# A change to a kernel

A Trainium2 kernel in Tile for eight cores. Each change is traced through the code before it is run; then its result is given, and at the end why.

## The inputs

From the reference program:

~~~python
D_MODEL = 1024
BATCH = 1
SEQ = 512
DEPTH = 2
HEAD_DIM = 64
ROPE_THETA = 10000.0
RMS_EPS = 1e-6
Q_BLOCK = 128
NEG_INF = -1e30
FORCE = 1e30
POOL_WINDOWS = (2, 4, 8, 16)
POOL_GROUPS = len(POOL_WINDOWS)
POOL_GROUP_DIM = D_MODEL // 16
POOL_DIM = POOL_GROUPS * POOL_GROUP_DIM
POOL_MAXW = max(POOL_WINDOWS)
NSA_HEADS = D_MODEL // 128
NSA_KV_GROUPS = 2
NSA_HPG = NSA_HEADS // NSA_KV_GROUPS
NSA_DIM = NSA_HEADS * HEAD_DIM
NSA_KV_DIM = NSA_KV_GROUPS * HEAD_DIM
CMP_BLOCK = 32
CMP_STRIDE = 16
CMP_HIDDEN = 256
SEL_BLOCK = 64
SEL_COUNT = 16
WINDOW = 512
MOBA_HEADS = 4
MOBA_DIM = MOBA_HEADS * HEAD_DIM
MOBA_BLOCK = 256
MOBA_TOPK = 3
D_FF = ((8 * D_MODEL + 3 * 256 - 1) // (3 * 256)) * 256
IN_SIZES = (POOL_DIM, NSA_DIM, 6 * NSA_KV_DIM, 3 * NSA_HEADS, 3 * MOBA_DIM, 3 * D_MODEL)
IN_COLS = sum(IN_SIZES)
kernel_name = "hybrid_pool_nsa_moba_block"
_drawn_inputs = setup_float32
def setup_float32(seed: int = 0) -> dict:
    key = jax.random.key(0)
    ks = jax.random.split(key, 20)
    f32 = jnp.float32
    def nrm(k, shape, s):
        return jax.random.normal(k, shape, f32) * s
    return {
        "x": nrm(ks[0], (BATCH, SEQ, D_MODEL), 1.0),
        "attn_norm": 1.0 + nrm(ks[1], (DEPTH, D_MODEL), 0.05),
        "w_in": nrm(ks[2], (DEPTH, D_MODEL, IN_COLS), D_MODEL ** -0.5),
        "b_in": nrm(ks[3], (DEPTH, IN_COLS), 0.02),
        "pool_w": nrm(ks[4], (DEPTH, POOL_GROUPS, POOL_GROUP_DIM, POOL_GROUP_DIM), POOL_GROUP_DIM ** -0.5),
        "pool_scale": 1.0 + nrm(ks[5], (DEPTH, POOL_DIM), 0.05),
        "cmp_pos": nrm(ks[6], (DEPTH, 2, CMP_BLOCK, HEAD_DIM), 0.1),
        "cmp_w1": nrm(ks[7], (DEPTH, 2, CMP_BLOCK * HEAD_DIM, CMP_HIDDEN), (CMP_BLOCK * HEAD_DIM) ** -0.5),
        "cmp_b1": nrm(ks[8], (DEPTH, 2, CMP_HIDDEN), 0.02),
        "cmp_w2": nrm(ks[9], (DEPTH, 2, CMP_HIDDEN, HEAD_DIM), CMP_HIDDEN ** -0.5),
        "cmp_b2": nrm(ks[10], (DEPTH, 2, HEAD_DIM), 0.02),
        "w_br_pool": nrm(ks[11], (DEPTH, POOL_DIM, D_MODEL), POOL_DIM ** -0.5),
        "w_br_nsa": nrm(ks[12], (DEPTH, NSA_DIM, D_MODEL), NSA_DIM ** -0.5),
        "w_br_moba": nrm(ks[13], (DEPTH, MOBA_DIM, D_MODEL), MOBA_DIM ** -0.5),
        "w_out": nrm(ks[14], (DEPTH, D_MODEL, D_MODEL), D_MODEL ** -0.5),
        "ffn_norm": 1.0 + nrm(ks[15], (DEPTH, D_MODEL), 0.05),
        "w_gate": nrm(ks[16], (DEPTH, D_MODEL, D_FF), D_MODEL ** -0.5),
        "w_up": nrm(ks[17], (DEPTH, D_MODEL, D_FF), D_MODEL ** -0.5),
        "w_down": nrm(ks[18], (DEPTH, D_FF, D_MODEL), D_FF ** -0.5),
        "final_norm": 1.0 + nrm(ks[19], (D_MODEL,), 0.05),
    }
def setup_float32(seed=0):
    import zlib
    import numpy as np
    out = dict(_drawn_inputs(seed))
    spreads = {}
    factors = {'cmp_pos': 2.688, 'cmp_b1': 8.0, 'cmp_b2': 7.329}
    for name, (base, spread) in spreads.items():
        noise = np.random.default_rng([zlib.crc32(name.encode()), seed]).standard_normal(out[name].shape)
        drawn = base * np.exp(spread * noise) if base else spread * noise
        out[name] = __import__('jax').numpy.asarray(drawn.astype(out[name].dtype))
    for name, factor in factors.items():
        out[name] = (out[name] * factor).astype(out[name].dtype)
    return out
def setup_inputs():
    return {k: jnp.asarray(v).astype(jnp.bfloat16) for k, v in setup_float32(0).items()}
~~~

## The kernel

This version passes the check below. Parts that the changes do not touch are left out, as marked.

~~~python
import numpy as np
import ml_dtypes
import concourse.bass as bass
import concourse.tile as tile
from concourse import mybir
BF = mybir.dt.bfloat16
F32 = mybir.dt.float32
ACT = mybir.ActivationFunctionType
ALU = mybir.AluOpType
AX = mybir.AxisListType
GROUPS = [list(range(8))]
S = 512
H = 256
D = 1024
FF = (128, 128, 96)
NEG = -1e30
EPS = 1e-6
C8 = ("core_a", "core_b", "hbm")
def input_shard_spec():
    return {
        "pool_w": (None, ("core_a", "core_b"), None, "hbm"),
        "pool_scale": (None, C8),
        "cmp_pos": (None, "core_b", None, None),
        "cmp_w1": (None, "core_b", None, "hbm"),
        "cmp_b1": (None, "core_b", "hbm"),
        "cmp_w2": (None, "core_b", "hbm", None),
        "cmp_b2": (None, "core_b", None),
        "w_br_pool": (None, None, C8),
        "w_br_nsa": (None, None, C8),
        "w_br_moba": (None, None, C8),
        "w_out": (None, None, C8),
        "ffn_norm": (None, C8),
# ... lines 33 to 38 stand in the diff
    return [4 + c, 24 + m, 16 + g, 28 + m, 20 + g, 12 + 2 * b + g, 18 + g, m, 22 + g, 32 + m]
def _tables():
    bf = ml_dtypes.bfloat16
    q = np.arange(128)
    ident = np.eye(128, dtype=np.float32)
    causal = np.where(q[None, :] <= q[:, None], 0.0, NEG)
    tok = np.arange(S).reshape(4, 128)
# ... lines 46 to 48 left out
    valid = (q >= 31).astype(np.float32).reshape(128, 1)
    inv = (10000.0 ** (-np.arange(0, 64, 2, dtype=np.float32) / 64.0)).astype(np.float32)
    ang = np.arange(S, dtype=np.float32)[:, None] * inv[None, :]
# ... lines 52 to 57 left out
    static = np.concatenate([ident, causal, cmpmask, base, valid, valid], 1).astype(np.float32).astype(bf)
    per_core = []
    for c in range(8):
# ... lines 61 to 72 left out
        hot = np.zeros((128, 16), np.float32)
        for i, row in enumerate(_bias_rows(c)):
            if i < 9:
                hot[row, i] = 1.0
            else:
                hot[row, 14 + c % 2] = 1.0
        hot[c, 10] = 1.0
        for i in range(3):
            hot[8 * i + c, 11 + i] = 1.0
        per_core.append(np.concatenate([cm, first, rest, prev, sel, hot], 1))
    return static, np.stack(per_core).astype(np.float32).astype(bf)
def kernel(tc, ins, outs):
# ... lines 85 to 88 left out
    def pool(name, bufs, space=None):
        p = tc.tile_pool(name=name, bufs=bufs, **({"space": space} if space else {}))
        pools.append(p)
        return p.__enter__()
    cp = pool("const", 1)
    wp = pool("weights", 1)
    wk = pool("work", 2)
    PS = bass.MemoryType.PSUM
    ps_mm = pool("ps_mm", 3, PS)
    ps_s = pool("ps_s", 2, PS)
    ps_t = pool("ps_t", 2, PS)
    ps_o = pool("ps_o", 1, PS)
    pid = nc.sync.partition_id()
    pida = nc.scalar.partition_id()
    x = ins["x"]
    w_in = ins["w_in"]
    b_in = ins["b_in"]
    CB = [cp.tile([64, 8, 15 + h], F32, name=f"cb{h}") for h in range(2)]
    A8 = [cp.tile([128, 2, H], BF, name=f"a8_{h}") for h in range(2)]
    B8 = [cp.tile([128, 4, H], BF, name=f"b8_{h}") for h in range(2)]
    C8b = [cp.tile([128, 2, H], BF, name=f"c8_{h}") for h in range(2)]
    M8 = [cp.tile([128, 8, H], BF, name=f"m8_{h}") for h in range(2)]
    X8 = [cp.tile([128, 8, H], BF, name=f"x8_{h}") for h in range(2)]
# ... lines 112 to 120 stand in the diff
    cst = cp.tile([128, 898], BF, name="cst")
    nc.scalar.dma_start(out=cst[:], in_=tab_static[:])
    ident = cst[:, 0:128]
    causal = cst[:, 128:256]
    cmpmask = cst[:, 256:384].rearrange("p (t n) -> p t n", n=32)
    base = cst[:, 384:896].rearrange("p (c t d) -> p c t d", c=2, t=4)
    valid = cst[:, 896:897]
    gT0 = cp.tile([128, 8], BF, name="gT0")
    nc.scalar.dma_start(out=gT0[:], in_=ins["attn_norm"][0, :].rearrange("(p j) -> p j", j=8))
    csc = cp.tile([128, 928], BF, name="csc")
    nc.scalar.dma_start(out=csc[:], in_=tab_core[bass.ds(pida, 1)].rearrange("o p f -> (o p) f"))
    base_c = csc[:, 0:512].rearrange("p (c t d) -> p c t d", c=2, t=4)
# ... lines 133 to 138 stand in the diff
    def t_slices(p):
        g = p // 4
        m = p // 2
        b = (p // 2) % 2
# ... lines 143 to 168 stand in the diff
    BGR = wp.tile([24, 2, 128], BF, name="bgr")
    BNR = wp.tile([8, 6], BF, name="bnr")
    ANR = wp.tile([8, 128], BF, name="anr")
    def load_bias(eng):
        eng.dma_start(out=BR[0:24], in_=b_in[:, 0:1536].rearrange("l (r c) -> r l c", c=64))
        eng.dma_start(out=BR[24:36], in_=b_in[:, 1560:2328].rearrange("l (r c) -> r l c", c=64))
        eng.dma_start(out=BNR[:].rearrange("p (l c) -> p l c", l=2), in_=b_in[:, 1536:1560].rearrange("l (r c) -> r l c", c=3))
        eng.dma_start(out=BGR[:], in_=b_in[:, 2328:5400].rearrange("l (r c) -> r l c", c=128))
# ... lines 177 to 188 stand in the diff
            nc.tensor.matmul(pc[:, 64:96], lhsT=hot[0:36, 15:16], rhs=BR[:, l, 32:64], start=False, stop=True)
            nc.tensor.matmul(pc[:, 96:99], lhsT=hot[0:8, 10:11], rhs=BNR[:, 3 * l : 3 * l + 3], start=True, stop=True)
            nc.scalar.copy(BTT[0:1, l, 512:611], pc[:])
        pg = ps_mm.tile([128, 7], F32, name="mm", tag="mm")
        for l in range(2):
            nc.tensor.matmul(pg[:, 3 * l : 3 * l + 3], lhsT=BGR[:, l, :], rhs=hot[0:24, 11:14], start=True, stop=True)
        nc.tensor.matmul(pg[:, 6:7], lhsT=ANR[:], rhs=hot[0:8, 10:11], start=True, stop=True)
        bgf = wp.tile([128, 7], F32, name="bgf")
        nc.vector.tensor_scalar(out=bgf[:, 0:6], in0=pg[:, 0:6], scalar1=0.5, scalar2=None, op0=ALU.mult)
        nc.vector.tensor_copy(bgf[:, 6:7], pg[:, 6:7])
        for l in range(2):
            BT.append(BTT[:, l, :])
            BG.append(bgf[:, 3 * l : 3 * l + 3])
        return bgf[:, 6:7]
    def load_gates(l, eng, p):
        wg = wp.tile([128, 8, 384], BF, name=f"wg{l}")
        for i in range(3):
            eng.dma_start(
                out=wg[:, :, i * 128 : i * 128 + 128],
                in_=w_in[l, :, bass.ds(2328 + i * 1024 + p * 128, 128)].rearrange("(p k) c -> p k c", k=8),
            )
# ... lines 210 to 217 stand in the diff
        eng.dma_start(out=w2[:, :, 0:64], in_=ins["cmp_w2"][:, 0].rearrange("l p c -> p l c"))
        pos = wp.tile([32, 2, 64], BF, name="pos")
        eng.dma_start(out=pos[:], in_=ins["cmp_pos"][:, 0].rearrange("l p c -> p l c"))
# ... lines 221 to 238 stand in the diff
            PW.append(pw[:, l, :])
            B1.append(sf[:, l : l + 1])
            B2.append(sf[0:64, 2 + l : 3 + l])
            PSC.append(sf[0:32, 4 + l : 5 + l])
            GF.append(sf[:, 6 + l : 7 + l])
    def load_br(l, eng):
        for lst, key, j in ((WA, "w_br_pool", 2), (WC, "w_br_moba", 2), (WB, "w_br_nsa", 4), (WO, "w_out", 8)):
            w = wp.tile([128, j, 128], BF, name=f"{key}{l}")
            eng.dma_start(out=w[:], in_=ins[key][l].rearrange("(p j) c -> p j c", j=j))
            lst.append(w)
    def load_ffn(l, eng):
        for lst, key in ((WGA, "w_gate"), (WUP, "w_up")):
            w = wp.tile([128, 8, 352], BF, name=f"{key}{l}", tag=("wga" if key == "w_gate" else "wup") + str(l))
            eng.dma_start(out=w[:], in_=ins[key][l].rearrange("(p j) c -> p j c", j=8))
            lst.append(w)
        wd = wp.tile([128, 22, 128], BF, name=f"w_down{l}")
        rows = ins["w_down"][l].rearrange("(c r) f -> c r f", c=8)
        for c in range(8):
            o = wd[16 * c : 16 * c + 16]
            eng.dma_start(
                out=o[:, 0:16, :].rearrange("a (q j) f -> a q (j f)", q=2),
                in_=rows[c, 0:256, :].rearrange("(q a j) f -> a q (j f)", q=2, j=8),
            )
            eng.dma_start(
                out=o[:, 16:22, :].rearrange("a j f -> a (j f)"),
# ... lines 264 to 288 stand in the diff
        if slot < 2:
            nc.scalar.mul(o, base, 0.125)
        else:
            nc.scalar.copy(o, base_c if slot == 5 else base)
    mhalf = cp.tile([128, 2], F32, name="mhalf")
    nc.vector.memset(mhalf[:], -0.5)
    onesm = cp.tile([128, 128], BF, name="onesm")
    nc.vector.memset(onesm[:], 1.0)
    ones8 = cp.tile([128, 1], BF, name="ones8")
    nc.vector.memset(ones8[:], 1.0 / D)
    half = cp.tile([128, 128], BF, name="half")
    nc.vector.tensor_scalar(out=half[:], in0=ident, scalar1=0.5, scalar2=None, op0=ALU.mult)
    idle = cp.tile([128, 256], BF, name="idle")
    nc.vector.memset(idle[:], 0.0)
    def warm(p, n):
        for _ in range(n):
            nc.tensor.matmul(p[:, 0:256], lhsT=idle[:, 0:128], rhs=idle[:], start=True, stop=True)
    xres = cp.tile([128, S], F32, name="xres")
    parity = {"std": 0, "rot": 0, "p0": 0, "vc": 0}
    def zeroed(shape, name):
        t = cp.tile(shape, BF, name=name)
# ... lines 310 to 315 left out
    QZ = zeroed([128, S], "qz")
    MZ = zeroed([128, S], "mz")
    KQ = cp.tile([128, 2, S], BF, name="kq")
    CL = cp.tile([64, S], BF, name="cl")
    V = zeroed([128, 4, 320], "v")
    TH = cp.tile([128, 4, 4], F32, name="th")
    nc.vector.memset(TH[:], 1.0)
    KC = zeroed([128, 2, 128], "kc")
    hT = {}
    def stats_cols(ms):
        rc = wk.tile([128, 2], F32, name="rc")
        nc.gpsimd.tensor_tensor(out=rc[:], in0=ms[:], in1=mhalf[:], op=ALU.pow)
        return ms, rc
    def stats_rows(st):
        ms, rc = st
        rch = wk.tile([128, 2], F32, name="rch")
        nc.vector.tensor_scalar(out=rch[:], in0=rc[:], scalar1=0.5, scalar2=None, op0=ALU.mult)
        k = parity["std"] = parity["std"] ^ 1
        nc.vector.tensor_tensor(out=SCP[k][:, :, 0], in0=ms[:], in1=rc[:], op=ALU.mult)
        pr = ps_s.tile([128, H], F32, name="sc", tag="sc")
# ... lines 336 to 340 left out
    def stats_spread(st):
        ms, rc = st
        pb = ps_s.tile([128, H], F32, name="sc", tag="sc")
        for i in range(2):
            dr = wk.tile([128, 128], BF, name="dr")
            nc.vector.tensor_scalar(out=dr[:], in0=ident, scalar1=rc[:, i : i + 1], scalar2=None, op0=ALU.mult)
            nc.tensor.matmul(pb[:, i * 128 : i * 128 + 128], lhsT=onesm[:], rhs=dr[:], start=True, stop=True)
        rb = wk.tile([128, H], BF, name="rb")
        nc.scalar.copy(rb[:], pb[:])
        return rb
    def first_norm(h):
        ht = wk.tile([128, 8, H], BF, name="ht", tag="ht")
        ms = wk.tile([128, 2], F32, name="ms")
        ss = wk.tile([128, 2], F32, name="ss")
        for tt in (2 * h, 2 * h + 1):
            i = tt % 2
            junk = wk.tile([128, D], BF, name="junk", bufs=1)
            nc.scalar.activation(junk[:], xt[h][:, i, :], ACT.Square, accum_out=ss[:, i : i + 1])
            pt = ps_t.tile([128, 8, 128], BF, name="pt", tag="pt")
            xv = xt[h][:, i, :].rearrange("p (f j) -> p j f", j=8)
            for j in range(8):
                nc.tensor.transpose(pt[:, j, :], xv[:, j, :], ident)
            nc.vector.tensor_tensor(
                out=ht[:, :, i * 128 : i * 128 + 128],
                in0=pt[:],
                in1=gT0[:].unsqueeze(2).to_broadcast([128, 8, 128]),
                op=ALU.mult,
            )
        nc.vector.tensor_scalar(out=ms[:], in0=ss[:], scalar1=1.0 / D, scalar2=EPS, op0=ALU.mult, op1=ALU.add)
        return ht[:], stats_cols(ms)
    def residual():
        pt = ps_t.tile([128, 4, 128], BF, name="pt", tag="pt")
        for tt in range(4):
            nc.tensor.transpose(pt[:, tt, :], xo[:, tt, :], ident)
        nc.scalar.copy(xres[:].rearrange("p (t f) -> p t f", t=4), pt[:])
    def next_norm(h):
        pc = ps_s.tile([128, 2], F32, name="sc", tag="sc")
        for i in range(2):
            nc.tensor.matmul(pc[:, i : i + 1], lhsT=S8[h][:, i * 128 : i * 128 + 128], rhs=ones8[:], start=True, stop=True)
        ms = wk.tile([128, 2], F32, name="ms")
        nc.vector.tensor_scalar(out=ms[:], in0=pc[:], scalar1=EPS, scalar2=None, op0=ALU.add)
        return stats_cols(ms)
    norms = {}
    def project(l, h):
        ht, st = first_norm(h) if l == 0 else (X8[h][:], None)
        rows = None
        for tt in (2 * h, 2 * h + 1):
            if l == 0 or tt % 2:
                yield
            sl = slice((tt % 2) * 128, (tt % 2) * 128 + 128)
# ... lines 391 to 402 stand in the diff
            for p, lo, hi in parts:
                nc.tensor.matmul(p[:], lhsT=std[:, sl], rhs=BT[l][:, lo:hi], start=False, stop=True)
            if tt % 2:
                norms[h] = (ht, stats_spread(st))
            t1 = wk.tile([128, 384], BF, name="t1")
            i = tt % 2
            rs = rc[:, i : i + 1]
            nc.vector.scalar_tensor_tensor(out=t1[:], in0=p1[:], scalar=rs, in1=rope[:, 0, tt, :], op0=ALU.mult, op1=ALU.mult)
            t2 = wk.tile([128, 384], BF, name="t2")
            pv = p1[:].rearrange("p (h two d) -> p h two d", two=2, d=32)
            tv = t2[:].rearrange("p (h two d) -> p h two d", two=2, d=32)
            rv = rope[:, 1, tt, :].rearrange("p (h two d) -> p h two d", two=2, d=32)
            for a in range(2):
                nc.vector.scalar_tensor_tensor(
                    out=tv[:, :, a, :], in0=pv[:, :, 1 - a, :], scalar=rs, in1=rv[:, :, a, :], op0=ALU.mult, op1=ALU.mult
# ... lines 418 to 420 left out
            nc.vector.tensor_tensor(out=r[:, 0:384], in0=t1[:], in1=t2[:], op=ALU.add)
            nc.scalar.activation(V[:, tt, 0:224], p2[:, 0:224], ACT.Copy, scale=rs)
            nc.scalar.activation(TH[:, tt, 0:3], p2[:, 224:227], ACT.Tanh, scale=rch[:, i : i + 1])
            rot[tt] = r
        yield
    rot = {}
    def transposes(l, h):
        for tt in (2 * h, 2 * h + 1):
            r = rot[tt]
            gl = slice(tt * 128, tt * 128 + 128)
            pt = ps_t.tile([128, 4, 128], BF, name="pt", tag="pt")
            for i in range(3):
                nc.tensor.transpose(pt[:, i, :], r[:, i * 128 : i * 128 + 128], ident)
            nc.tensor.transpose(pt[:, 3, :], r[:, 320:448], ident)
            nc.scalar.copy(QZ[0:64, gl], pt[0:64, 0, :])
            nc.vector.tensor_copy(KQ[:, :, gl], pt[:, 1:3, :])
            nc.vector.tensor_copy(MZ[64:128, gl], pt[64:128, 0, :])
            nc.scalar.copy(CL[:, gl], pt[0:64, 3, :])
            yield
    def compress(l, h):
# ... lines 441 to 447 left out
        for rows, src in ((slice(0, 64), span_lo), (slice(64, 128), span_up)):
            nc.vector.tensor_tensor(
                out=f[rows], in0=src, in1=posT[rows].unsqueeze(2).to_broadcast([64, 16, nb]), op=ALU.add
            )
        pz = ps_s.tile([128, nb], F32, name="sc", tag="sc")
# ... lines 453 to 455 left out
        nc.vector.tensor_scalar(out=z[:], in0=pz[:], scalar1=B1[l], scalar2=None, op0=ALU.add)
        z2 = wk.tile([128, nb], F32, name="z2", tag="z2")
        nc.vector.tensor_tensor(out=z2[:], in0=z[:], in1=z[:], op=ALU.mult)
        z3 = wk.tile([128, nb], F32, name="z3", tag="z3")
        nc.vector.tensor_scalar(out=z3[:], in0=z2[:], scalar1=0.044715, scalar2=1.0, op0=ALU.mult, op1=ALU.add)
        z4 = wk.tile([128, nb], F32, name="z4", tag="z4")
        nc.vector.tensor_tensor(out=z4[:], in0=z3[:], in1=z[:], op=ALU.mult)
        zt = wk.tile([128, nb], F32, name="zt", tag="zt")
        nc.scalar.activation(zt[:], z4[:], ACT.Tanh, scale=0.7978845608028654)
        hid = wk.tile([128, nb], BF, name="hid", tag="hid")
        nc.vector.scalar_tensor_tensor(out=hid[:], in0=zt[:], scalar=1.0, in1=z[:], op0=ALU.add, op1=ALU.mult)
        yield
        po = ps_s.tile([128, nb], F32, name="sc", tag="sc")
        nc.tensor.matmul(po[:], lhsT=W2[l], rhs=hid[:], start=True, stop=True)
        co = wk.tile([64, nb], F32, name="co", tag=f"co{h}")
        nc.vector.tensor_scalar(out=co[:], in0=po[0:64], scalar1=0.5, scalar2=B2[l], op0=ALU.mult, op1=ALU.add)
        send([(CB[h][:], co[:], "R p f -> S p R f", None)], [CB[h][:]])
        yield
# ... lines 474 to 480 stand in the diff
                nc.tensor.matmul(p[:], lhsT=WG[l][:, j, i * 128 : i * 128 + 128], rhs=ht[:, j, :], start=(j == 0), stop=(j == 7))
            gs = wk.tile([128, H], BF, name="gs")
            nc.vector.tensor_tensor(out=gs[:], in0=p[:], in1=rb[:], op=ALU.mult)
            th = wk.tile([128, H], BF, name=f"gth{i}")
# ... lines 485 to 494 stand in the diff
            o = pd[:, i * 128 : i * 128 + 128]
            nc.tensor.matmul(o, lhsT=V[:, tt, 64:192], rhs=poolm[:, 0 if tt == 0 else 1, :], start=True, stop=(tt == 0))
            if tt:
# ... lines 498 to 508 stand in the diff
        if flip[0]:
            nc.scalar.copy(o, i)
        else:
            nc.vector.tensor_copy(o, i)
    def cmp_keys(l, h):
        nb = 15 + h
        tmp = wk.tile([64, 2, 8, nb], F32, name="ctmp", tag="ctmp")
        nc.vector.tensor_tensor(
            out=tmp[:],
            in0=CB[h][:].unsqueeze(1).to_broadcast([64, 2, 8, nb]),
            in1=cmpsel.unsqueeze(3).to_broadcast([64, 2, 8, nb]),
            op=ALU.mult,
        )
        with nc.allow_low_precision("compressed keys and values are bf16 operands"):
            nc.vector.tensor_reduce(
                out=KC[0:64, :, (0 if h == 0 else 15) : 15 + 16 * h],
                in_=tmp[:].rearrange("p s r n -> p s n r"),
                axis=AX.X,
                op=ALU.add,
            )
        nn = 15 + 16 * h
        pvc = ps_t.tile([128, 128], BF, name="pt", tag="pt")
# ... lines 531 to 542 stand in the diff
        ol = slice((qt % 2) * 128, (qt % 2) * 128 + 128)
# ... lines 544 to 550 stand in the diff
            k_ = KC[:, 0, 0:nn] if b == 0 else KQ[:, 1 if b == 2 else 0, 0:w]
            nc.tensor.matmul(sc[:], lhsT=q_, rhs=k_, start=True, stop=False)
            if b == 0:
                nc.tensor.matmul(sc[:], lhsT=ident, rhs=cmpmask[:, qt, 0:nn], start=False, stop=True)
            else:
                nc.tensor.matmul(sc[:, w - 128 : w], lhsT=ident, rhs=causal, start=False, stop=True)
            nc.vector.tensor_reduce(out=m4[:, b : b + 1], in_=sc[:], axis=AX.X, op=ALU.max, negate=True)
# ... lines 558 to 571 stand in the diff
            dg = wk.tile([128, 128], BF, name="dg", tag=f"dg{b}")
            nc.vector.tensor_scalar(out=dg[:], in0=half[:], scalar1=c4[:, b : b + 1], scalar2=None, op0=ALU.mult)
            if b == 0:
                pt = ps_t.tile([128, 128], F32, name="pt", tag="pt")
                nc.tensor.matmul(pt[:], lhsT=probs[0][:], rhs=dg[:], start=True, stop=True)
                pT = wk.tile([128, 128], BF, name="pT0")
                evac(pT[:], pt[:])
            else:
                pt = ps_t.tile([128, max(nk, 2), 128], F32, name="pt", tag="pt")
                if b == 3:
                    warm(pt[:].rearrange("p k c -> p (k c)"), 4)
                for k in range(nk):
                    nc.tensor.matmul(pt[:, k, :], lhsT=probs[b][:, k * 128 : k * 128 + 128], rhs=dg[:], start=True, stop=True)
                pT = wk.tile([128, nk, 128], BF, name="pT", tag=f"pT{b}")
                evac(pT[:], pt[:, 0:nk, :])
            turned[b] = pT
        def gather(b):
            pT = turned[b]
            if b == 0:
                nc.tensor.matmul(po[:, 0, :], lhsT=pay[h, "vc"][:], rhs=pT[:], start=False, stop=True)
                return
            for k in range(nk):
                if b == 3:
                    nc.tensor.matmul(po[:, 1, :], lhsT=V[:, k, 192:320], rhs=pT[:, k, :], start=(k == 0), stop=(k == nk - 1))
                else:
                    vs = V[:, k, 128 * (b - 1) : 128 * b]
                    nc.tensor.matmul(po[:, 0, :], lhsT=vs, rhs=pT[:, k, :], start=(b == 1 and k == 0), stop=False)
        turn(3)
# ... lines 600 to 622 stand in the diff
        ts = []
        for i, (w, buf, n) in enumerate(((WA, A8, 2), (WB, B8, 4), (WC, C8b, 2))):
            p = ps_mm.tile([128, H], F32, name="mm", tag="mm")
            for j in range(n):
                nc.tensor.matmul(p[:], lhsT=w[l][:, j, :], rhs=buf[h][:, j, :], start=(j == 0), stop=(j == n - 1))
            t = wk.tile([128, H], BF, name=f"mg{i}")
            nc.vector.scalar_tensor_tensor(out=t[:], in0=ths[i][:], scalar=1.0, in1=p[:], op0=ALU.add, op1=ALU.mult)
            ts.append(t)
        u = wk.tile([128, H], BF, name="mgu")
        nc.vector.tensor_tensor(out=u[:], in0=ts[0][:], in1=ts[2][:], op=ALU.add)
        m = wk.tile([128, H], BF, name="mgp")
        nc.vector.tensor_tensor(out=m[:], in0=u[:], in1=ts[1][:], op=ALU.add)
        send([(M8[h][:], m[:], "R (a j) f -> S (R a) j f", {"j": 8})], [M8[h][:]])
        yield
    def add_residual(h, p):
        xs = xres[:, h * H : h * H + H]
        nc.vector.scalar_tensor_tensor(out=xs, in0=p[:], scalar=0.5, in1=xs, op0=ALU.mult, op1=ALU.add)
        return xs
    def send_x(h, xs, g):
        xg = wk.tile([128, H], BF, name="xg")
        nc.vector.tensor_scalar(out=xg[:], in0=xs, scalar1=g, scalar2=None, op0=ALU.mult)
        sq = wk.tile([128, H], BF, name="sq")
        nc.scalar.activation(sq[:], xs, ACT.Square)
        yield
        pq = ps_s.tile([128, H], F32, name="sc", tag="sc")
        nc.tensor.matmul(pq[:], lhsT=onesm[:], rhs=sq[:], start=True, stop=True)
        st = wk.tile([1, H], BF, name="st")
        nc.vector.tensor_copy(st[:], pq[0:1])
        send(
            [
                (X8[h][:], xg[:], "R (a j) f -> S (R a) j f", {"j": 8}),
                (S8[h][0:8], st[:], "R p f -> S (R p) f", None),
            ],
            [X8[h][:], S8[h][:]],
        )
    def out_proj(l, h):
        p = ps_mm.tile([128, H], F32, name="mm", tag="mm")
        for j in range(8):
            nc.tensor.matmul(p[:], lhsT=WO[l][:, j, :], rhs=M8[h][:, j, :], start=(j == 0), stop=(j == 7))
        yield from send_x(h, add_residual(h, p), GF[l])
        yield
    def ffn_up(l, h):
        ht = X8[h][:]
        st = rb = None
        for q, m in enumerate(FF):
            pg = ps_mm.tile([128, H], F32, name="mm", tag="mm")
            pu = ps_mm.tile([128, H], F32, name="mm", tag="mm")
            for p, w in ((pg, WGA), (pu, WUP)):
                for j in range(8):
# ... lines 672 to 677 stand in the diff
            nc.vector.tensor_tensor(out=gs[0:m, :], in0=pg[0:m, :], in1=rb[0:m, :], op=ALU.mult)
            th = wk.tile([128, H], BF, name="fth")
            nc.scalar.activation(th[0:m, :], gs[0:m, :], ACT.Tanh, scale=0.5)
            us = wk.tile([128, H], BF, name="fu")
            nc.vector.tensor_tensor(out=us[0:m, :], in0=pu[0:m, :], in1=rb[0:m, :], op=ALU.mult)
            w = wk.tile([128, H], BF, name="fw")
            nc.vector.tensor_tensor(out=w[0:m, :], in0=us[0:m, :], in1=gs[0:m, :], op=ALU.mult)
            md = wk.tile([128, H], BF, name="fm", tag=f"fm{q}")
            nc.vector.scalar_tensor_tensor(out=md[0:m, :], in0=th[0:m, :], scalar=1.0, in1=w[0:m, :], op0=ALU.add, op1=ALU.mult)
            send([(MD[h][q][:], md[0:m, :], "R (a j) f -> S (R a) j f", {"j": m // 16})], [MD[h][q][:]])
            yield
    def ffn_down(l, h):
        p = ps_mm.tile([128, H], F32, name="mm", tag="mm")
        i = 0
        for q, m in enumerate(FF):
            for j in range(m // 16):
                nc.tensor.matmul(p[:], lhsT=WDN[l][:, i, :], rhs=MD[h][q][:, j, :], start=(i == 0), stop=(i == 21))
                i += 1
            if q < 2:
                yield
        xs = add_residual(h, p)
        if l == 0:
            yield from send_x(h, xs, g1)
        else:
            final_send(h, xs)
# ... lines 703 to 731 stand in the diff
        nc.tensor.transpose(pt[:], POSB[l], ident[0:32, 0:32])
        p = wp.tile([128, 16], BF, name=f"post{l}")
        v = pt[:].rearrange("p (j two) -> p two j", two=2)
# ... lines 735 to 741 stand in the diff
            sem = cc.sems[state["i"]]
            state["i"] += 1
            total = 0
            for dst, src, pat, sizes in items:
                total += cc.remote_dma_broadcast_einops(dst, src, remote_sem=sem, repeat=pat, sizes=sizes)
            cc.wait_inc(sem, total, acquire=acquire)
        g1 = None
        def first_extras():
            nonlocal g1
# ... lines 751 to 756 stand in the diff
        def positions(l):
            make_pos(l)
            yield
# ... lines 760 to 776 stand in the diff
            if name not in made:
                kind, l = name[0], int(name[-1])
                which = name[1] if len(name) == 3 else ""
                if kind == "S":
                    made[name] = attend(l, "ABCD".index(which))
                elif name == "X0":
# ... lines 783 to 799 stand in the diff
    for p in reversed(pools):
        p.__exit__(None, None, None)
~~~

## The check

Each version is built for the chip and then run in the instruction-level simulator with its race detector on. The run must end, and the outputs must be finite and agree with the reference within bounds. A version can fail by a data race, a semaphore race, a deadlock, NaN or inf, wrong values, a read of memory that it has not written, or a refusal by the build. The simulator fills memory that was never written with NaN and refuses most reads of bytes that still belong to an earlier tile. Tile gives a tile its slot at its first write; tiles of one tag take their slots in the order in which the code first writes them, while other ready work may be reordered; a deadlock over slots is found when the kernel is built. The race detector takes semaphore waits and drains, with what follows from them, as order. Queue order serves between TensorE's matmuls and transposes, except in the row-tile case below; on another engine it does not order a compute instruction's write after an earlier compute instruction's read, whatever the distance. It also counts as data races, when nothing orders them, two engines on one PSUM bank and 32-partition quadrant, reads included; two matmuls from different row tiles of one tiling mode into one bank and quadrant; and two Pool instructions in which different Q7 cores both read or both write the same 16 partitions, the cores being counted from each operand's start partition. A wait on an engine's compute instruction covers its earlier compute instructions. Most reads of SBUF or PSUM bytes last written under another tensor's name are refused, padding included.

## Change 1, to the kernel above

~~~diff
--- before.py
+++ after.py
@@ -33,6 +33,7 @@
         "w_gate": (None, None, C8),
         "w_up": (None, None, C8),
         "w_down": (None, None, C8),
+        "final_norm": (C8,),
     }
 def _bias_rows(c):
     g, m, b = c // 4, c // 2, (c // 2) % 2
@@ -112,9 +113,10 @@
     S8 = [cp.tile([128, H], BF, name=f"s8_{h}") for h in range(2)]
     MD = [[cp.tile([128, m // 16, H], BF, name=f"md{q}_{h}") for q, m in enumerate(FF)] for h in range(2)]
     FIN = M8
+    SF = [cp.tile([128, 8, 2], F32, name=f"sfin{h}") for h in range(2)]
     for h in range(2):
         nc.vector.memset(S8[h][:], 0.0)
-    shared = [t[:] for t in CB + A8 + B8 + C8b + M8 + X8 + S8 + MD[0] + MD[1]]
+    shared = [t[:] for t in CB + SF + A8 + B8 + C8b + M8 + X8 + S8 + MD[0] + MD[1]]
     xt = [wp.tile([128, 2, D], BF, name=f"xt{h}", tag=("wga1", "wup1")[h])[:] for h in range(2)]
     xr3 = x.rearrange("b (t p) d -> (b p) t d", p=128)
     nc.sync.dma_start(out=xt[0], in_=xr3[:, 0:2, :])
@@ -133,6 +135,7 @@
     poolm = csc[:, 512:896].rearrange("p (c t) -> p c t", c=3)
     hot = csc[:, 912:928]
     cmpsel = csc[0:64, 896:912].rearrange("p (s r) -> p s r", s=2)
+    pay = {}
     WT, WG, BT, BG = [], [], [], []
     WA, WB, WC, WO, WGA, WUP, WDN = [], [], [], [], [], [], []
     W1, W2, POSB, B1, B2, PW, PSC, GF = [], [], [], [], [], [], [], []
@@ -143,26 +146,29 @@
         return [
             (0, 1, 256 + p * 64, 0, 64),
             (2, 2, 1024 + g * 64, 256, 64),
+            (5, 1, 768 + b * 128 + g * 64, 0, 64),
             (1, 2, 1560 + m * 64, 256, 64),
-            (5, 1, 768 + b * 128 + g * 64, 0, 64),
             (6, 2, 1152 + g * 64, 256, 64),
             (7, 1, m * 64, 0, 64),
             (9, 1, 2072 + p * 32, 0, 32),
             (9.5, 1, 1536 + p * 3, 0, 3),
         ]
-    def load_t(l, engs, p):
-        wt = wp.tile([128, 8, 612], BF, name=f"wt{l}", tag="wt")
-        k = 0
+    def load_t(l, eng, p):
+        wa = wp.tile([128, 8, 384], BF, name=f"wta{l}", tag="wta")
+        wb = wp.tile([128, 8, 228], BF, name=f"wtb{l}", tag="wtb")
+        WT.append((wa, wb))
         for slot, cnt, src, stride, n in t_slices(p):
             for i in range(cnt):
                 d = int(slot * 64) + 128 * i
-                eng = engs[k % len(engs)]
-                k += 1
+                w = wa if d < 384 else wb
+                d = d % 384
+                if l:
+                    nc.vector.memset(w[:, 0, d : d + 1], 0.0)
                 eng.dma_start(
-                    out=wt[:, :, d : d + n],
+                    out=w[:, :, d : d + n],
                     in_=w_in[l, :, bass.ds(src + stride * i, n)].rearrange("(p k) c -> p k c", k=8),
                 )
-        WT.append(wt)
+                yield
     BTT = wp.tile([128, 2, 612], BF, name="btt")
     nc.vector.memset(BTT[:], 0.0)
     BR = wp.tile([36, 2, 64], BF, name="br")
@@ -177,12 +183,14 @@
         eng.dma_start(out=ANR[:], in_=ins["attn_norm"][1, :].rearrange("(r c) -> r c", c=128))
     def make_bias():
         for l in range(2):
-            pb = ps_mm.tile([1, 512], F32, name="mm", tag="mm")
+            pb = ps_mm.tile([128, 512], F32, name="mm", tag="mm")
+            if l == 0:
+                warm(pb, 14)
             for i in range(8):
                 nc.tensor.matmul(
-                    pb[:, i * 64 : i * 64 + 64], lhsT=hot[0:36, i : i + 1], rhs=BR[:, l, :], start=True, stop=True
+                    pb[0:1, i * 64 : i * 64 + 64], lhsT=hot[0:36, i : i + 1], rhs=BR[:, l, :], start=True, stop=True
                 )
-            nc.scalar.copy(BTT[0:1, l, 0:512], pb[:])
+            nc.scalar.copy(BTT[0:1, l, 0:512], pb[0:1])
             pc = ps_mm.tile([1, 99], F32, name="mm", tag="mm")
             nc.tensor.matmul(pc[:, 0:64], lhsT=hot[0:36, 8:9], rhs=BR[:, l, :], start=True, stop=True)
             nc.tensor.matmul(pc[:, 64:96], lhsT=hot[0:36, 14:15], rhs=BR[:, l, 0:32], start=True, stop=False)
@@ -210,8 +218,13 @@
         WG.append(wg)
     def load_w1(l, eng):
         w1 = wp.tile([128, 16, 128], BF, name=f"w1_{l}", tag="w1")
-        eng.dma_start(out=w1[:], in_=ins["cmp_w1"][l, 0].rearrange("(j p) h -> p j h", p=128))
+        src = ins["cmp_w1"][l, 0].rearrange("(j p) h -> p j h", p=128)
         W1.append(w1)
+        for j in range(0, 16, 4):
+            if l:
+                nc.vector.memset(w1[:, j, 0:1], 0.0)
+            eng.dma_start(out=w1[:, j : j + 4, :], in_=src[:, j : j + 4, :])
+            yield
     def load_small(eng):
         w2 = wp.tile([128, 2, 128], BF, name="w2")
         nc.vector.memset(w2[:], 0.0)
@@ -221,18 +234,20 @@
         pw = wp.tile([128, 2, 128], BF, name="pw")
         nc.vector.memset(pw[:], 0.0)
         eng.dma_start(out=pw[0:64, :, 0:32], in_=ins["pool_w"][:, 0].rearrange("l p c -> p l c"))
-        sm = wp.tile([128, 8], BF, name="sm")
+        sm = wp.tile([128, 9], BF, name="sm")
         eng.dma_start(out=sm[:, 0:2], in_=ins["cmp_b1"][:, 0].rearrange("l p -> p l"))
         eng.dma_start(out=sm[0:64, 2:4], in_=ins["cmp_b2"][:, 0].rearrange("l p -> p l"))
         eng.dma_start(out=sm[0:32, 4:6], in_=ins["pool_scale"].rearrange("l p -> p l"))
         eng.dma_start(out=sm[:, 6:8], in_=ins["ffn_norm"].rearrange("l p -> p l"))
+        eng.dma_start(out=sm[:, 8:9], in_=ins["final_norm"][:].unsqueeze(1))
         return w2, pos, pw, sm
     def make_small(w2, pos, pw, sm):
-        sf = wp.tile([128, 8], F32, name="sf")
+        sf = wp.tile([128, 9], F32, name="sf")
         nc.vector.tensor_copy(sf[:, 0:2], sm[:, 0:2])
         nc.vector.tensor_scalar(out=sf[0:64, 2:4], in0=sm[0:64, 2:4], scalar1=0.5, scalar2=None, op0=ALU.mult)
         nc.vector.tensor_copy(sf[0:32, 4:6], sm[0:32, 4:6])
-        nc.vector.tensor_copy(sf[:, 6:8], sm[:, 6:8])
+        nc.vector.tensor_copy(sf[:, 6:9], sm[:, 6:9])
+        pay["fn"] = sf[:, 8:9]
         for l in range(2):
             W2.append(w2[:, l, :])
             POSB.append(pos[:, l, :])
@@ -264,25 +279,23 @@
                 in_=rows[c, 256:352, :].rearrange("(a j) f -> a (j f)", j=6),
             )
         WDN.append(wd)
-    load_t(0, [nc.sync], pid)
+    for _ in load_t(0, nc.sync, pid):
+        pass
     load_bias(nc.gpsimd)
     small = load_small(nc.gpsimd)
     nc.sync.dma_start(out=xt[1], in_=xr3[:, 2:4, :])
+    for _ in load_w1(0, nc.sync):
+        pass
+    load_gates(0, nc.sync, pid)
     xo = cp.tile([128, 4, 128], BF, name="xo")
     nc.sync.dma_start(
         out=xo[:], in_=x[0, :, bass.ds(pid * 128, 128)].rearrange("(t p) c -> p t c", p=128)
     )
-    load_w1(0, nc.sync)
-    load_gates(0, nc.sync, pid)
     load_br(0, nc.sync)
     load_ffn(0, nc.sync)
-    load_t(1, [nc.sync], pid)
-    load_w1(1, nc.sync)
     load_gates(1, nc.sync, pid)
     load_br(1, nc.sync)
     load_ffn(1, nc.sync)
-    fn = cp.tile([128, D], BF, name="fn")
-    nc.sync.dma_start(out=fn[:], in_=ins["final_norm"][:].partition_broadcast(128))
     rope = cp.tile([128, 2, 4, 384], BF, name="rope")
     for slot in range(6):
         o = rope[:, :, :, slot * 64 : slot * 64 + 64]
@@ -391,12 +404,14 @@
             p1 = ps_mm.tile([128, 384], F32, name="mm", tag="mm")
             p2 = ps_mm.tile([128, 227], F32, name="mm", tag="mm")
             parts = ((p1, 0, 384), (p2, 384, 611))
-            for p, lo, hi in parts:
+            if l == 0 and tt == 0:
+                warm(p1, 6)
+            for p, w in ((p1, WT[l][0][:]), (p2, WT[l][1][:, :, 0:227])):
                 for j in range(8):
-                    nc.tensor.matmul(p[:], lhsT=ht[:, j, sl], rhs=WT[l][:, j, lo:hi], start=(j == 0), stop=False)
-                    if st is None and j == 3:
+                    nc.tensor.matmul(p[:], lhsT=ht[:, j, sl], rhs=w[:, j, :], start=(j == 0), stop=False)
+                    if st is None and j == 0:
                         st = next_norm(h)
-                    if rows is None and p is p2 and j == 3:
+                    if rows is None and p is p2 and j == 5:
                         rows = stats_rows(st)
             rch, std = rows
             rc = st[1]
@@ -474,7 +489,7 @@
     gate = {}
     def gates(l, h):
         ht, rb = norms[h]
-        ths = []
+        ths = gate[h] = []
         for i in range(3):
             p = ps_mm.tile([128, H], F32, name="mm", tag="mm")
             for j in range(8):
@@ -485,10 +500,6 @@
             nc.scalar.activation(th[:], gs[:], ACT.Tanh, bias=BG[l][:, i : i + 1], scale=0.5)
             ths.append(th)
             yield
-        gate[h] = ths
-        pay[h, "a"] = pool_mix(l, h)
-        yield
-    pay = {}
     def pool_mix(l, h):
         pd = ps_s.tile([128, H], F32, name="sc", tag="sc")
         for i, tt in enumerate((2 * h, 2 * h + 1)):
@@ -498,11 +509,13 @@
                 nc.tensor.matmul(o, lhsT=V[:, tt - 1, 64:192], rhs=poolm[:, 2, :], start=False, stop=True)
         d = wk.tile([128, H], BF, name="d")
         nc.scalar.copy(d[:], pd[:])
+        yield
         py = ps_s.tile([128, H], F32, name="sc", tag="sc")
         nc.tensor.matmul(py[:], lhsT=PW[l], rhs=d[:], start=True, stop=True)
         a = wk.tile([32, H], BF, name="apay")
         nc.vector.tensor_scalar(out=a[:], in0=py[0:32], scalar1=PSC[l], scalar2=None, op0=ALU.mult)
-        return a
+        send([(A8[h][:], a[:], "R (a j) f -> S (R a) j f", {"j": 2})], [A8[h][:]])
+        yield
     flip = [0]
     def evac(o, i):
         flip[0] ^= 1
@@ -531,12 +544,13 @@
         nc.tensor.transpose(pvc[:], KC[:, 1, :], ident)
         vc = VC[h]
         nc.scalar.copy(vc[0:nn, 0:64], pvc[0:nn, 0:64])
-        pay[h, "b"] = wk.tile([64, H], BF, name="bpay")
-        pay[h, "c"] = wk.tile([32, H], BF, name="cpay")
         pay[h, "vc"] = vc
         yield
     def attend(l, qt):
         h = qt // 2
+        if qt % 2 == 0:
+            pay[h, "b"] = wk.tile([64, H], BF, name="bpay")
+            pay[h, "c"] = wk.tile([32, H], BF, name="cpay")
         nn = 15 + 16 * h
         nk = qt + 1
         qs = slice(qt * 128, qt * 128 + 128)
@@ -544,7 +558,7 @@
         m4 = wk.tile([128, 4], F32, name="m4")
         s4 = wk.tile([128, 4], F32, name="s4")
         probs = [None] * 4
-        for b in (1, 2, 3, 0):
+        def scores(b):
             w = nn if b == 0 else nk * 128
             sc = ps_s.tile([128, w], F32, name="sc", tag="sc")
             q_ = MZ[:, qs] if b == 3 else QZ[:, qs]
@@ -558,14 +572,19 @@
             pr = PR0[qt % 2] if b == 0 else wk.tile([128, w], BF, name="pr", tag=f"pr{b}")
             nc.scalar.activation(pr[:, 0:w], sc[:], ACT.Exp, bias=m4[:, b : b + 1], accum_out=s4[:, b : b + 1])
             probs[b] = pr
-            if b != 1:
-                yield
+        scores(1)
+        scores(2)
+        yield
+        scores(3)
+        yield
         r4 = wk.tile([128, 4], F32, name="r4")
-        nc.vector.reciprocal(r4[:], s4[:])
         c4 = wk.tile([128, 4], F32, name="c4")
-        nc.vector.scalar_tensor_tensor(out=c4[:], in0=TH[:, qt, :], scalar=1.0, in1=r4[:], op0=ALU.add, op1=ALU.mult)
-        if qt == 0:
-            nc.vector.tensor_tensor(out=c4[:, 0:1], in0=c4[:, 0:1], in1=valid, op=ALU.mult)
+        def coef(a, b):
+            nc.vector.reciprocal(r4[:, a:b], s4[:, a:b])
+            nc.vector.scalar_tensor_tensor(
+                out=c4[:, a:b], in0=TH[:, qt, a:b], scalar=1.0, in1=r4[:, a:b], op0=ALU.add, op1=ALU.mult
+            )
+        coef(1, 4)
         po = ps_o.tile([128, 2, 128], F32, name="po", tag="po")
         turned = {}
         def turn(b):
@@ -600,23 +619,24 @@
         turn(1)
         yield
         gather(3)
+        nc.scalar.copy(pay[h, "c"][:, ol], po[0:32, 1, :])
+        if qt % 2:
+            send([(C8b[h][:], pay[h, "c"][:], "R (a j) f -> S (R a) j f", {"j": 2})], [C8b[h][:]])
         turn(2)
+        yield
+        scores(0)
+        yield
         gather(1)
+        coef(0, 1)
+        if qt == 0:
+            nc.vector.tensor_tensor(out=c4[:, 0:1], in0=c4[:, 0:1], in1=valid, op=ALU.mult)
         turn(0)
         yield
         gather(2)
         gather(0)
         nc.vector.tensor_copy(pay[h, "b"][:, ol], po[0:64, 0, :])
-        nc.scalar.copy(pay[h, "c"][:, ol], po[0:32, 1, :])
         if qt % 2:
-            send(
-                [
-                    (A8[h][:], pay[h, "a"][:], "R (a j) f -> S (R a) j f", {"j": 2}),
-                    (C8b[h][:], pay[h, "c"][:], "R (a j) f -> S (R a) j f", {"j": 2}),
-                    (B8[h][:], pay[h, "b"][:], "R (a j) f -> S (R a) j f", {"j": 4}),
-                ],
-                [A8[h][:], B8[h][:], C8b[h][:]],
-            )
+            send([(B8[h][:], pay[h, "b"][:], "R (a j) f -> S (R a) j f", {"j": 4})], [B8[h][:]])
         yield
     def merge(l, h):
         ths = gate[h]
@@ -672,6 +692,8 @@
                     nc.tensor.matmul(p[0:m, :], lhsT=w[l][:, j, 128 * q : 128 * q + m], rhs=ht[:, j, :], start=(j == 0), stop=(j == 7))
                     if st is None and j == 3:
                         st = next_norm(h)
+                if w is WGA:
+                    yield
             if rb is None:
                 rb = stats_spread(st)
             gs = wk.tile([128, H], BF, name="fg")
@@ -703,29 +725,39 @@
         yield
     def final_send(h, xs):
         xb = wk.tile([128, H], BF, name="xb")
-        nc.vector.tensor_copy(xb[:], xs)
+        nc.vector.tensor_scalar(out=xb[:], in0=xs, scalar1=pay["fn"], scalar2=None, op0=ALU.mult)
+        sq = wk.tile([128, H], BF, name="sq")
+        nc.scalar.activation(sq[:], xs, ACT.Square)
         pt = ps_t.tile([128, 2, 128], BF, name="pt", tag="pt")
         for i in range(2):
             nc.tensor.transpose(pt[:, i, :], xb[:, i * 128 : i * 128 + 128], ident)
         fp = wk.tile([128, H], BF, name="fp")
-        nc.scalar.copy(fp[:].rearrange("p (t f) -> p t f", t=2), pt[:])
-        send([(FIN[h][:], fp[:], "R p f -> S p R f", None)], [FIN[h][:]])
+        nc.vector.tensor_copy(fp[:].rearrange("p (t f) -> p t f", t=2), pt[:])
+        pc = ps_s.tile([128, 2], F32, name="sc", tag="sc")
+        for i in range(2):
+            nc.tensor.matmul(pc[:, i : i + 1], lhsT=sq[:, i * 128 : i * 128 + 128], rhs=ones8[:], start=True, stop=True)
+        st = wk.tile([128, 2], F32, name="fst")
+        nc.scalar.copy(st[:], pc[:])
+        send(
+            [(SF[h][:], st[:], "R p f -> S p R f", None), (FIN[h][:], fp[:], "R p f -> S p R f", None)],
+            [FIN[h][:], SF[h][:]],
+        )
     def final(h):
+        ms = wk.tile([128, 2], F32, name="ms")
+        nc.vector.tensor_reduce(out=ms[:], in_=SF[h][:].rearrange("p r t -> p t r"), axis=AX.X, op=ALU.add)
+        m2 = wk.tile([128, 2], F32, name="m2")
+        nc.vector.tensor_scalar(out=m2[:], in0=ms[:], scalar1=EPS, scalar2=None, op0=ALU.add)
+        _, rc = stats_cols(m2)
         for i in range(2):
             tt = 2 * h + i
             v = FIN[h][:, :, i * 128 : i * 128 + 128]
-            junk = wk.tile([128, 8, 128], BF, name="junk2", tag="junk", bufs=1)
-            ss = wk.tile([128, 1], F32, name="ss1")
-            nc.scalar.activation(junk[:], v, ACT.Square, accum_out=ss[:])
-            r0 = wk.tile([128, 1], F32, name="r0")
-            nc.vector.tensor_scalar(out=r0[:], in0=ss[:], scalar1=1.0 / D, scalar2=EPS, op0=ALU.mult, op1=ALU.add)
-            r1 = wk.tile([128, 1], F32, name="r1")
-            nc.gpsimd.tensor_tensor(out=r1[:], in0=r0[:], in1=mhalf[:, 0:1], op=ALU.pow)
             y = wk.tile([128, 8, 128], BF, name="y", tag="ht")
-            nc.vector.scalar_tensor_tensor(
-                out=y[:], in0=v, scalar=r1[:], in1=fn[:].rearrange("p (r f) -> p r f", r=8), op0=ALU.mult, op1=ALU.mult
-            )
-            nc.sync.dma_start(out=out[0, tt * 128 : tt * 128 + 128, :].rearrange("p (r f) -> p r f", r=8), in_=y[:])
+            if i:
+                nc.scalar.activation(y[:], v, ACT.Copy, scale=rc[:, i : i + 1])
+            else:
+                nc.vector.tensor_scalar(out=y[:], in0=v, scalar1=rc[:, i : i + 1], scalar2=None, op0=ALU.mult)
+            eng = nc.scalar if i else nc.sync
+            eng.dma_start(out=out[0, tt * 128 : tt * 128 + 128, :].rearrange("p (r f) -> p r f", r=8), in_=y[:])
     POST = []
     def make_pos(l):
         pt = ps_t.tile([64, 32], BF, name="pt", tag="pt")
@@ -735,7 +767,7 @@
         nc.vector.tensor_copy(p[0:64, :], v[:, 0, :])
         nc.vector.tensor_copy(p[64:128, :], v[:, 1, :])
         POST.append(p)
-    nsem = 34
+    nsem = 44
     state = {"i": 0}
     with tc.collective(replica_groups=GROUPS, shared_outs=shared, sems=nsem) as cc:
         def send(items, acquire):
@@ -751,6 +783,9 @@
             g1 = make_bias()
             make_small(*small)
             yield
+        def later():
+            yield from load_t(1, nc.sync, pid)
+            yield from load_w1(1, nc.sync)
         def rest():
             residual()
             yield
@@ -760,17 +795,21 @@
         def finish(h):
             final(h)
             yield
+        early = [
+            "TA X TA TA OP RA TB RA SA GA CA SA GA SB CA GA PA SB PA Y TB",
+            "TA TA DB0 OP RA DB0 DB0 RA SA GA DB0 CA SA GA SB CA GA PA SB PA TB",
+        ]
+        tail = (
+            "TB L SA L RB SA KA GB SA SB L SA RB L SA SB L SB GB L SC SB L SB CB SC L GB SD L CB PB SC L SD PB L MA SC "
+            "L KB SC SD L SC L SC OA SD SD L SD OA SD UA UA UA MB UA UA UA DA OB DA OB DA"
+        )
+        late = [" DA UB UB UB UB UB UB", " UB UB UB UB UB UB FA DB DB DB FB"]
         order = [
-            "TA0 X0 TA0 TA0 OP0 RA0 TB0 RA0 SA0 GA0 CA0 SA0 GA0 CA0 SB0 GA0 GA0 TB0 SB0 KA0 SA0 TB0 SA0 SB0 RB0 SA0 SA0 "
-            "SB0 RB0 SC0 SB0 SB0 CB0 GB0 SC0 CB0 SD0 Y0 GB0 MA0 GB0 SD0 GB0 KB0 SC0 SC0 OA0 SC0 SD0 OA0 SC0 SD0 SD0 SD0 "
-            "UA0 UA0 MB0 UA0 DA0 OB0 DA0 OB0 DA0 DA0 UB0 UB0 UB0",
-            "TA1 TA1 DB0 OP1 RA1 DB0 DB0 RA1 SA1 DB0 GA1 CA1 SA1 GA1 CA1 SB1 GA1 GA1 TB1 SB1 KA1 SA1 TB1 SA1 SB1 RB1 SA1 SA1 "
-            "SB1 RB1 SC1 SB1 SB1 CB1 GB1 SC1 CB1 SD1 GB1 MA1 GB1 SD1 GB1 KB1 SC1 SC1 OA1 SC1 SD1 OA1 SC1 SD1 SD1 SD1 "
-            "UA1 UA1 MB1 UA1 DA1 OB1 DA1 OB1 DA1 UB1 UB1 UB1 FA1 DB1 DB1 DB1 FB1",
+            [t if t[-1] == "0" else t + str(l) for t in (early[l] + " " + tail + late[l]).split() if l == 0 or t != "L"] for l in range(2)
         ]
         made = {}
         stages = {
-            "T": project, "R": transposes, "C": compress, "G": gates, "K": cmp_keys,
+            "T": project, "P": pool_mix, "R": transposes, "C": compress, "G": gates, "K": cmp_keys,
             "M": merge, "O": out_proj, "U": ffn_up, "D": ffn_down,
         }
         def step(name):
@@ -783,17 +822,19 @@
                     made[name] = first_extras()
                 elif name == "Y0":
                     made[name] = rest()
+                elif name == "L0":
+                    made[name] = later()
                 elif kind == "O" and which == "P":
                     made[name] = positions(l)
                 elif kind == "F":
                     made[name] = finish("AB".index(which))
                 else:
                     made[name] = stages[kind](l, "AB".index(which))
-            next(made[name])
+            assert next(made[name], 'done') is None, name
         ET = mybir.EngineType
         with tc.manual_schedule(engines={ET.PE, ET.Pool}):
             for names in order:
-                for name in names.split():
+                for name in names:
                     step(name)
         for name, g in made.items():
             assert next(g, "done") == "done", name
~~~

### Trace

1. The hunks, in order.
 - `final_norm` becomes sharded over `C8`, so each core holds 128 values.
 - `SF[h]` [128,8,2] F32 joins `shared`; `pay = {}` moves up.
 - `load_t` becomes a generator filling `wta` (384 columns) and `wtb` (228), with memsets for layer 1; `load_w1` does the same in four pieces.
 - `make_bias` widens `pb` to [128,512] and warms it.
 - `sm` and `sf` gain column 8; `fn` is removed; layer 1's `load_t`/`load_w1` move to `L` steps; `xo` is loaded later.
 - `project` reads two weight tiles, warms `p1`, and moves the `next_norm` and `stats_rows` points.
 - `gates` loses `pool_mix`, which becomes stage `P` with its own send.
 - `attend` runs branch 0 late and sends `C8b` and `B8` separately.
 - `ffn_up` yields after the gate half.
 - `final_send`/`final` exchange sums of squares through `SF`.
 - `nsem` becomes 44, and the orders are rewritten.

2. Do the split weights cover every column read? Slots put `d` at 0, 128, 256, 320, 64 and 192, which fill `wa[0:384]`. Then 384, 512, 448, 576 (32 wide) and 608 (3 wide) map to 0, 128, 64, 192 and 224 in `wb`, which fills 0:227. The read is `WT[l][1][:, :, 0:227]`. Column 227 is never written and never read.

3. How many `L` steps are there? `t_slices` counts are 1+2+1+2+2+1+1+1 = 11 yields, and `load_w1` adds 4, so 15. The tail holds 15 `L` tokens, and layer 1 filters them out. The closing `next(g, "done")` then finds the generator finished.

4. Could layer 1's weights overwrite layer 0's? `wta` has one slot. The first `L` follows the third `TB0`, so all its readers are already in the code. `nc.vector.memset(w[:, 0, d : d + 1], 0.0)` waits for the slot, and each DMA covers that column, so it waits for its memset and through it for the matmuls. The twelfth `L` starts `w1_1`; both `CB0` steps come before it. `WT[1]` and `W1[1]` exist before layer 1 uses them.

5. The `make_bias` bank is 512 × 4 = 2048 bytes, one bank. Fourteen warm matmuls write `pb[:, 0:256]`; then `pb[0:1, ...]` is rewritten with `start=True`, and ACT copies only row 0. Both are TensorE writes starting at row 0. `idle` is set before any step runs.

6. Do step counts match the yields? A token too many would trip `assert next(made[name], 'done') is None`.
 - `T`: 3 in layer 0, 2 in layer 1; the tokens agree.
 - `G` 3, `P` 2, `R` 2, `C` 2, `K` 1, `M` 1, `O` 2 all agree.
 - `U`: two per part, 6; tokens are 6 for A and 6 for B.
 - `D`: 4 in layer 0 (DA 3+1, `DB0` 4) and 3 in layer 1.
 - `S`: 7 yields. SA and SB have 2 early and 5 in the tail; SC and SD have 7 in the tail.

7. Is branch 0 ready when `scores(0)` runs at step 5? SA's steps 3 and 4 precede `KA`, and step 5 follows it. `KB` stands directly before SC's fifth step, and SD's fifth is later. `pay[h, "vc"]` is set there and first used at step 7. `coef(1, 4)` reads `s4[:, 1:4]`, filled by branches 1 to 3; `coef(0, 1)` follows `scores(0)`. No unwritten column is read.

8. Slots in `attend`. `ps_o` has one slot, first written at step 4 by `gather(3)`. SA's step 7 precedes SB's step 4, SB7 precedes SC4, and SC7 precedes SD4. `m4` has two slots: SC's first write follows SA7, and SD's follows SB7. `pT1` lives from step 3 to step 6; SA and SB hold two, and SC3 follows SB7. No cycle arises.

9. Does the early read of `po` collide? ACT reads `po[0:32, 1, :]` in the bank into which `gather(1)` later writes `po[:, 0, :]`. Both are one tile, and Tile orders two engines on a bank of one tensor. The `start=True` of `gather(1)` clears bits, not data, over the 2 KiB bank, as the Trainium skill's PSUM page states; column block 1 is a finished group already copied.

10. `ps_mm` with the new yield: after the third `UA`, `pg` stays live while `MB` writes three tiles. Two slots remain, and each merge tile is consumed by its `scalar_tensor_tensor` before the third is needed. `pu` takes a slot only at its first write after the yield. Slots come from a free pool, so `pg` does not block the third.

11. Separate sends: might `A8[0]` in layer 1 land before another core's `MA0` has read it? `PA1` needs `V` from `TA1`, which needs `X8[0]` from all cores. Each core's `X8[0]` send in `DA0` follows its own `MA0` through `M8`, `OA0` and `MD`. `B8` and `C8b` come later still. `A8[1]` follows the same chain through `MB0` and `DB0`.

12. Sends per layer and half: compress 1, pool 1, C 1, B 1, merge 1, out 1, up 3, down 1, thus 10; four times is 40 against 44. The former version used 32 of 34, so spare semaphores are no novelty.

13. The final norm. `sq` is [features, tokens]; the matmul with `ones8` = 1/1024 gives each core's share per token in `pc`. `fst` [128,2] goes to `SF[h]` as p R f, matching [128,8,2], and `[FIN[h][:], SF[h][:]]` is acquired before the reduce. Eight shares sum to the mean, EPS is added once, and Pool applies the power on SBUF operands. All is F32. `xb` is multiplied by `pay["fn"]`, feature-wise, with the sharding used for `ffn_norm`; `sq` is taken from the unscaled `xs`. `FIN` aliases `M8`: a half's final send needs every core's `MD`, sent after that core's `out_proj` read `M8`.

14. Space: `wta` + `wtb` is 6144 + 3648 = 9792 bytes, what `wt` took; `fn` frees 2048 and the additions are a few small tiles.

15. Weighing: no fault survives. The riskiest new access is the reload of the single-slot weight tiles during layer 0, closed by the wait for the slot. Next is the early `A8` send, closed by the dependence on every core's `X8`. What remains open is how the builder takes `ins["final_norm"][:].unsqueeze(1)` and the small `SF` broadcast, which resembles the `CB` one. The forecast is a pass.

Verdict before the run: it passes the check (chance of passing: 85 in 100).

### Result

The version passed the check.

## Why change 1 passed

A near version deadlocked:

~~~text
concourse.bass_interp.DeadlockException: Deadlock detected!
Tile po_1106 (needed by I-1142, InstMatmult from kernel.py::614) is waiting for a slot of tag 'po' (without tag= or offset=, a tile's tag is its name) of pool 'ps_o' (bufs=1); all of that tag's slots are held by po_1016.
If the tiles on a line above must be live at the same time, raise bufs= for their tag or give some of them another tag.
Core 0, ins I-1143, InstMatmult from kernel.py::614 deadlocked waiting for instruction I-1142, InstMatmult from kernel.py::614 to start in instruction I-1143
[cut]
~~~

From that version to this one:

~~~diff
--- before.py
+++ after.py
@@ -802,5 +802,5 @@
         tail = (
             "TB L SA L RB SA KA GB SA SB L SA RB L SA SB L SB GB L SC SB L SB CB SC L GB SD L CB PB SC L SD PB L MA SC "
-            "L KB SC SD L SC SD L SC OA SD L SD OA SD UA UA UA MB UA UA UA DA OB DA OB DA"
+            "L KB SC SD L SC L SC OA SD SD L SD OA SD UA UA UA MB UA UA UA DA OB DA OB DA"
         )
         late = [" DA UB UB UB UB UB UB", " UB UB UB UB UB UB FA DB DB DB FB"]
~~~

`ps_o` has one buffer, so all four attention passes share one slot of tag `po`. Each pass first writes it at its fourth step, with `gather(3)`, and holds it until `pay[h, "b"]` is copied out of `po` at its seventh. So SC's seventh step must stand before SD's fourth, because `tc.manual_schedule(engines={ET.PE, ET.Pool})` keeps TensorE in the written order.

The line that keeps it right is `"L KB SC SD L SC L SC OA SD SD L SD OA SD ..."`. Four SC and two SD stand before `KB`. After it come SC5, SD3, SC6, SC7, then SD4 to SD7.

The near version wrote `"L KB SC SD L SC SD L SC OA SD L SD OA SD ..."`, which is SC5, SD3, SC6, SD4, SC7. Its message has `po_1106` waiting, in I-1142, for a slot held by `po_1016`. Line 614 is the `po[:, 1, :]` matmul of `gather(3)`, and the two versions differ only in where one SD token stands, so this is SD's `gather(3)` waiting on SC's tile. SC's last matmuls into `po` lie behind I-1142 on TensorE, so the slot could never be freed. The single slot comes from the code, the wait from the message, and the two passes from the order strings.

The trace in hindsight. Step 8 decided it: "SC7 precedes SD4" is the exact order that the near version broke. One sentence is too broad: step 13's "All is F32" holds from the shares in `pc` to the power, but `sq` and `ones8`, from which the shares are made, are BF16, and so are `xb` and `fp`. Recounted: 15 `L` tokens against 11 + 4 yields, seven tokens for each attention pass, 40 sends against `nsem = 44`, 6144 + 3648 = 9792 bytes. Step 15 ranked the weight reload as riskiest and left the `po` order unnamed, though step 8 had closed it. The result settles the doubts that step 15 left open: the build takes `ins["final_norm"][:].unsqueeze(1)`, and the `SF` broadcast gives correct values. A simulator pass settles nothing about a chip.

To carry over. When a change re-interleaves generator steps under a fixed TensorE order, find for each single-buffered PSUM tag the step that first writes the tile and the step that last reads it, and check in the order string that one user's last step precedes the next user's first write.
